# A change to a kernel

A Trainium2 kernel in raw Bass. Each change is traced through the code before it is run; then its result is given, and at the end why.

## The inputs

From the reference program:

~~~python
D_MODEL = 4096
BATCH = 1
SEQ = 256
DEPTH = 1
HEAD_DIM = 128
W_A = D_MODEL // 4
W_B = D_MODEL // 2
W_C = D_MODEL - W_A - W_B
D_MIX = W_A + W_B + W_C
H_A = W_A // HEAD_DIM
DQK_A = HEAD_DIM // 2
DV_A = HEAD_DIM
GATE_CAP = 15.0
H_B = W_B // HEAD_DIM
HKV_B = 4
Q_LORA = 896
IDX_H = 16
IDX_D = 64
TOPK = 256
QBLK = 128
H_C = W_C // HEAD_DIM
DK_C = HEAD_DIM
DV_C = HEAD_DIM
CONV_K = 4
CHUNK = 64
EPS = 1e-6
IN_SPLITS = (H_A * DQK_A, H_A * DQK_A, W_A, H_A, H_A, W_A, W_A,
             Q_LORA, HKV_B * HEAD_DIM, HKV_B * HEAD_DIM, IDX_D, IDX_H, W_B,
             3 * W_C, H_C, H_C, W_C)
N_IN = sum(IN_SPLITS)
kernel_name = "hymba_style_mlstm_dsa_gdn_hybrid"
_drawn_inputs = setup_inputs
def setup_inputs(seed: int = 0) -> dict:
    key = jax.random.key(seed)
    ks = jax.random.split(key, 18)
    f32 = jnp.float32
    L = DEPTH
    def nrm(k, shape, scale):
        return scale * jax.random.normal(k, shape, f32)
    x = jax.random.normal(ks[0], (BATCH, SEQ, D_MODEL), f32)
    norm_g = 1.0 + nrm(ks[1], (L, D_MODEL), 0.02)
    w_in = nrm(ks[2], (L, D_MODEL, N_IN), D_MODEL ** -0.5)
    w_out = nrm(ks[3], (L, D_MIX, D_MODEL), D_MIX ** -0.5)
    m_ib = nrm(ks[4], (L, H_A), 0.1)
    m_fb = 3.0 + nrm(ks[5], (L, H_A), 0.5)
    m_norm_g = 1.0 + nrm(ks[6], (L, W_A), 0.02)
    a_cq_g = 1.0 + nrm(ks[7], (L, Q_LORA), 0.02)
    a_wuq = nrm(ks[8], (L, Q_LORA, W_B), Q_LORA ** -0.5)
    a_wuqi = nrm(ks[9], (L, Q_LORA, IDX_H * IDX_D), Q_LORA ** -0.5)
    a_qn_g = 1.0 + nrm(ks[10], (L, HEAD_DIM), 0.02)
    a_kn_g = 1.0 + nrm(ks[11], (L, HEAD_DIM), 0.02)
    a_ki_g = 1.0 + nrm(ks[12], (L, IDX_D), 0.02)
    a_ki_b = nrm(ks[13], (L, IDX_D), 0.02)
    d_conv_w = nrm(ks[14], (L, CONV_K, 3 * W_C), CONV_K ** -0.5)
    d_a_log = jnp.log(jax.random.uniform(ks[15], (L, H_C), f32, 1.0, 16.0))
    dt = jnp.exp(jax.random.uniform(ks[16], (L, H_C), f32, math.log(1e-3), math.log(1e-1)))
    d_dt_bias = dt + jnp.log(-jnp.expm1(-dt))
    d_norm_g = 1.0 + nrm(ks[17], (L, DV_C), 0.02)
    return {"x": x, "norm_g": norm_g, "w_in": w_in, "w_out": w_out,
            "m_ib": m_ib, "m_fb": m_fb, "m_norm_g": m_norm_g,
            "a_cq_g": a_cq_g, "a_wuq": a_wuq, "a_wuqi": a_wuqi, "a_qn_g": a_qn_g,
            "a_kn_g": a_kn_g, "a_ki_g": a_ki_g, "a_ki_b": a_ki_b,
            "d_conv_w": d_conv_w, "d_a_log": d_a_log, "d_dt_bias": d_dt_bias, "d_norm_g": d_norm_g}
def setup_inputs(seed=0):
    import zlib
    import numpy as np
    out = dict(_drawn_inputs(seed))
    spreads = {}
    factors = {'norm_g': 3.459,
     'm_ib': 8.0,
     'm_norm_g': 8.0,
     'a_cq_g': 7.461,
     'a_qn_g': 8.0,
     'a_kn_g': 8.0,
     'a_ki_g': 7.654,
     'a_ki_b': 8.0,
     'd_norm_g': 8.0}
    for name, (base, spread) in spreads.items():
        noise = np.random.default_rng([zlib.crc32(name.encode()), seed]).standard_normal(out[name].shape)
        drawn = base * np.exp(spread * noise) if base else spread * noise
        out[name] = jnp.asarray(drawn.astype(out[name].dtype))
    for name, factor in factors.items():
        out[name] = (out[name] * factor).astype(out[name].dtype)
    return out
~~~

## The kernel

This version passes the check below. Parts that the changes do not touch are left out, as marked.

~~~python
from contextlib import ExitStack
import concourse.bass as bass
from concourse import mybir
F32 = mybir.dt.float32
F32R = mybir.dt.float32r
BF16 = mybir.dt.bfloat16
ALU = mybir.AluOpType
ACT = mybir.ActivationFunctionType
AX_X = mybir.AxisListType.X
P = 128
D = 4096
SEQ = 256
M = SEQ // P
KT = D // P
HEAD = 128
W_A, W_B, W_C = D // 4, D // 2, D // 4
H_A, H_B, H_C = W_A // HEAD, W_B // HEAD, W_C // HEAD
# ... lines 18 to 28 left out
BIG = 3.3e38
C_AQ = 0
C_AK = C_AQ + H_A * DQK
C_AV = C_AK + H_A * DQK
C_AI = C_AV + W_A
C_AO = C_AI + 2 * H_A
C_AZ = C_AO + W_A
C_BCQ = C_AZ + W_A
C_BK = C_BCQ + Q_LORA
C_BV = C_BK + HKV * HEAD
C_BKI = C_BV + HKV * HEAD
C_BZ = C_BKI + IDX_D + IDX_H
C_CQKV = C_BZ + W_B
C_CB = C_CQKV + 3 * W_C
C_CZ = C_CB + 2 * H_C
N_IN = C_CZ + W_C
G_AI, G_AF, G_CB, G_CA, G_KI, G_WI, G_W = 0, 8, 16, 24, 32, 96, 112
R_NORM, R_CQ, R_QN, R_KN, R_KIG, R_KIB, R_MN, R_DN, R_N = 0, 32, 39, 40, 41, 42, 43, 51, 52
N_TAP = CONV_K * 3 * W_C // P
CH = 3 * W_C // P
RAW_BUFS = 4
SPLIT_BUFS = 4
AHEAD = SPLIT_BUFS - 1
X_AHEAD = 2
NX = KT // 2
X_PARTS = [(0, SEQ), (SEQ, 512)] + [(q, q + 512) for q in range(512, D, 512)]
RSQRT = 1597463007.0
NEWTON = 3
LEVELS = 7
UNITS = [(hg, m) for hg in range(H_C // 4) for m in range(M)]
USES = {"par": 2, "gt": 2, "gb": 1, "kx": 1, "conv": 1, "cn": 1, "ca": 2, "cg": 2, "ct": 1, "cm": 1, "cu": 1, "cv": 1,
        "ck": 1, "cs": 1, "cr": 1, "co": 2, "bt": 1, "bkt": 2, "bit": 2, "bsc": 2, "bqt": 2, "bs": 1, "bp": 1,
        "bo": 1, "at": 2, "ae": 2, "ap": 1, "yt": 1}
def plan():
    wide = 2
    blocks = []
    def block(kind, arg, operand, kts, per, width, matrix, col):
        blocks.append(dict(kind=kind, arg=arg, operand=operand, kts=kts, per=per, width=width, matrix=matrix,
                           col=col))
    full = list(range(KT))
    def project(kind, arg, col, width=512):
        block(kind, arg, "h", full, wide, width, "w_in", col)
    for j in range(6):
        project("conv", j, C_CQKV + 512 * j)
    project("gates", 512, C_BCQ + 512, Q_LORA - 512 + G_W)
    for j in range(2):
        project("silu", W_A + W_B + 512 * j, C_CZ + 512 * j)
    project("cq", 0, C_BCQ)
    project("bkv", 0, C_BK)
    project("bkv", 512, C_BV)
    for j in range(4):
        project("silu", W_A + 512 * j, C_BZ + 512 * j)
    for j in range(2):
        block("bi", j, "cq", list(range(QKT)), wide, 512, "wuqi", 512 * j)
    for j in range(4):
        project(("ao", "az")[j // 2], 512 * (j % 2), (C_AO, C_AZ)[j // 2] + 512 * (j % 2))
        block("bq", j, "cq", list(range(QKT)), wide, 512, "wuq", 512 * j)
    project("aqk", 0, C_AQ)
    project("aqk", 1, C_AK)
    project("av", 0, C_AV)
    project("av", 1, C_AV + 512)
    kt_a = W_A // P
    for n in range(D // 512):
        block("out1", n, "y", full[kt_a:], wide, 512, "w_out", 512 * n)
    for n in range(D // 512):
        block("out2", n, "y", full[:kt_a], wide, 512, "w_out", 512 * n)
    chunks, last = [], []
    for b, blk in enumerate(blocks):
        for i in range(0, len(blk["kts"]), blk["per"]):
            chunks.append((b, blk["kts"][i:i + blk["per"]]))
        last.append(len(chunks) - 1)
    woven = [[] for _ in chunks]
    def end(kind, arg=0):
        return next(last[b] for b, x in enumerate(blocks) if x["kind"] == kind and x["arg"] == arg)
    def weave(at, pieces, every=1):
        for piece in pieces:
            woven[at] += [] if piece is None else piece if isinstance(piece, list) else [piece]
            at += every
        return at
    for b, x in enumerate(blocks):
# ... lines 109 to 117 stand in the diff
    for u, (hg, m) in enumerate(UNITS):
# ... lines 119 to 146 stand in the diff
        for i, (name, arg) in enumerate(slot):
            slot[i] = (name, arg, use)
            order[name] = order.get(name, 0) + 1
            use += USES.get(name, 0)
    return blocks, chunks, last, woven, use
def hybrid_kernel(nc, x, norm_g, w_in, w_out, m_ib, m_fb, m_norm_g, a_cq_g, a_wuq, a_wuqi, a_qn_g, a_kn_g,
                  a_ki_g, a_ki_b, d_conv_w, d_a_log, d_dt_bias, d_norm_g, out):
    blocks, chunks, last, woven, _ = plan()
    U0 = NX + 1
    matrix = {
        "w_in": w_in[0].rearrange("(kt p) n -> p kt n", p=P),
        "w_out": w_out[0].rearrange("(kt p) n -> p kt n", p=P),
        "wuq": a_wuq[0].rearrange("(kt p) n -> p kt n", p=P),
        "wuqi": a_wuqi[0].rearrange("(kt p) n -> p kt n", p=P),
    }
    x_dram = x[0].rearrange("(m p) d -> p m d", p=P)
    out_dram = out[0].rearrange("(m p) d -> p m d", p=P)
    with ExitStack() as ctx:
        def sb(name, shape, dt=F32, stack=ctx):
            return stack.enter_context(nc.sbuf_tensor(name, shape, dt))
        def sem(name):
            return ctx.enter_context(nc.semaphore(name))
        def region(names):
            with ExitStack() as stack:
                return [sb(n, s, d, stack) for n, s, d in names]
        acc = [[ctx.enter_context(nc.psum_tensor(f"acc{b}{m}", [P, 512], F32)) for m in range(M)] for b in range(2)]
        mix = [ctx.enter_context(nc.psum_tensor(f"mix{b}", [P, 512], F32)) for b in range(4)]
        op_hi = sb("op_hi", [P, KT, SEQ], F32R)
        op_lo = sb("op_lo", [P, KT, SEQ], F32R)
        w_raw = sb("w_raw", [P, RAW_BUFS, 1024])
        w_hi = sb("w_hi", [P, SPLIT_BUFS, 1024], F32R)
        w_lo = sb("w_lo", [P, SPLIT_BUFS, 1024], F32R)
        _, csq_hi, _, csq_lo = region([("y_0", [P, W_A + 1024], F32), ("csq_hi", [P, 2, 512], F32R),
                                       ("y_1", [P, D - 1024], F32), ("csq_lo", [P, 2, 512], F32R)])
        y = sb("y", [P, M, D])
        kv = sb("kv", [P, M, 1024])
        ident = sb("ident", [P, P])
        ones = sb("ones", [P, P], F32R)
        sel = sb("sel", [8, 8, P], F32R)
        level = sb("level", [P, LEVELS, P], BF16)
        tri = sb("tri", [P, 2, P], BF16)
        cap = sb("cap", [P, P], BF16)
        low = sb("low", [P, P], BF16)
        par = sb("par", [P, R_N + N_TAP])
        small = sb("small", [P, M, G_W])
        rows_r, = region([("rows_r", [8, 6, SEQ], F32R)])
        rows = sb("rows", [8, 6, SEQ])
        gcol = sb("gcol", [P, 9, 8])
        gder = sb("gder", [P, 6, 8])
        hcol = sb("hcol", [8, 8])
        eps = sb("eps", [P, 1])
        ssq = sb("ssq", [P, M, NX // M])
        rstd = sb("rstd", [P, M])
        newton = sb("newton", [P, 8])
        newton2 = sb("newton2", [P, 8])
        newton_act = sb("newton_act", [P, 1])
        st = sb("st", [P, 48])
        kiT = sb("kiT", [P, SEQ])
        xs, norm_in = region([("xs", [P, M, D], F32), ("norm_in", [P, P], F32)])
        _, par_in, tap_in = region([("xs_", [P, M, D + P], F32), ("par_in", [P, P], F32), ("tap_in", [P, P], F32)])
        cT, c_kb, c_gam, c_at, c_bt, c_u, c_v, c_kd = region(
            [("cT", [P, CH, SEQ], F32)] + [(n, [P, 4, P], F32) for n in
             ("c_kb", "c_gam", "c_at", "c_bt", "c_u", "c_v", "c_kd")])
        c_s = c_kd
        kdup = kv[:, 1, 512:512 + SEQ].rearrange("p (m d) -> p m d", m=M)
        cq_hi, cq_lo, qs, b_sq, b_qT, b_kT, sc, b_s, b_p, b_pT, top8 = region(
            [("cq_hi", [P, QKT, SEQ], F32R), ("cq_lo", [P, QKT, SEQ], F32R), ("qs", [P, M, 512], F32),
             ("b_sq", [P, 1024], F32), ("b_qT", [P, 4, SEQ], F32), ("b_kT", [P, HKV, SEQ], F32),
             ("sc", [P, 3 * P], F32), ("b_s", [P, 512], F32), ("b_p", [P, 512], F32),
             ("b_pT", [P, 4, P], F32), ("top8", [P, 8], F32)])
        a_s, a_qT, a_kT, a_v, a_m, a_p, a_h, a_sq, acc0 = region(
            [("a_s", [P, M, 512], F32), ("a_qT", [P, 4, SEQ], F32), ("a_kT", [P, 4, SEQ], F32),
             ("a_v", [P, M, H_A, HEAD + 1], F32), ("a_m", [P, 3 * P], F32), ("a_p", [P, 3 * P], F32),
             ("a_h", [P, M, P], F32), ("a_sq", [P, P], F32), ("acc0", [P, M, W_A], F32)])
        par_in_ready = sem("par_in_ready")
        norm_in_ready = sem("norm_in_ready")
        x_ready = [sem(f"x_ready{q}") for q in range(len(X_PARTS))]
        raw_ready = [sem(f"raw_ready{b}") for b in range(RAW_BUFS)]
        const_ready = sem("const_ready")
        pool_step = sem("pool_step")
# ... lines 227 to 277 left out
        def raw_dmas(c):
# ... lines 279 to 283 left out
            if blk["kind"] == "gates":
                g0 = blk["width"] - G_W
                return [(dst[:, :, g:g + w], src[:, :, col:col + w]) for g, col, w in
                        ((0, blk["col"], g0), (g0 + G_AI, C_AI, 2 * H_A), (g0 + G_CB, C_CB, 2 * H_C),
# ... lines 288 to 328 left out
        def _(sp):
# ... lines 330 to 341 left out
            for c in range(1, NX - 2):
# ... lines 343 to 355 left out
            for c in range(NX - 2, len(chunks)):
# ... lines 357 to 364 left out
        def _(pool):
# ... lines 366 to 397 left out
            wait_read(pool, "bo", (HKV - 1, 2))
            for n in range(D // 512):
                if 512 * n == W_A:
                    for i in range(12, 16):
                        wait_read(pool, "yt", i)
# ... lines 403 to 408 left out
        def _(pe):
# ... lines 410 to 413 left out
            def chunk(c):
# ... lines 415 to 427 left out
                for i, kt, ms in order:
# ... lines 429 to 431 left out
                    if blk["operand"] == "cq":
                        wait_read(pe, "bt", kt // 2)
                    if blk["kind"] in ("out1", "out2") and blk["arg"] == 0:
                        wait_read(pe, "yt", kt // 2)
# ... lines 436 to 473 left out
            def conv(i, use):
                wait_stored(pe, "conv", i // 2)
# ... lines 476 to 481 left out
            def cn(i, use):
# ... lines 483 to 535 left out
            def cv(u, use):
# ... lines 537 to 541 left out
            def ck(u, use):
# ... lines 543 to 547 left out
            def cs(u, use):
                hg, m = UNITS[u]
                wait_read(pe, "co", u - 1, 1)
                heads4(use, lambda a: cT[:, 8 + 4 * hg + a, m * P:m * P + P], lambda a: c_s[:, a, :])
            def cr(u, use):
                wait_read(pe, "cu", (u, LEVELS - 1))
                wait_read(pe, "cv" if UNITS[u][1] == 0 else "cs", u)
                heads4(use, lambda a: c_u[:, a, :], lambda a: c_v[:, a, :])
            def co(u, use):
                hg, m = UNITS[u]
                wait_read(pe, "cr", u)
                heads4(use, lambda a: c_bt[:, a, :], lambda a: c_v[:, a, :])
                if m == 0:
                    wait_read(pe, "ck", u)
# ... lines 562 to 564 left out
            def bt(i, use):
# ... lines 566 to 582 left out
            def bkt(_, use):
                pe.wait_ge(bk_norm, 2)
                turn8(use, kv[:, :, 0:512])
            def bit(j, use):
                wait_stored(pe, "bi", j)
                turn8(use, qs)
            def bsc(arg, use):
                j, p = arg
                wait_read(pe, "kx", 0)
                wait_read(pe, "bit", j, p // 2)
# ... lines 593 to 602 left out
            def bs(arg, use):
                g, v = arg
                for i in range(2):
                    wait_read(pe, "bkt", 0, i)
# ... lines 607 to 616 left out
            def bp(arg, use):
                g, v = arg
                pe.wait_ge(b_exp, 3 * g + v + 1)
                wait_emptied(pe, use)
                for i in range(4):
                    ins = turn(bank(use)[:, i * P:i * P + P], b_p[:, i * P:i * P + P])
                end_fill(ins, use)
            def bo(arg, use):
                g, v = arg
                wait_read(pe, "bp", arg)
                wait_emptied(pe, use)
                for i in range(4):
                    val = kv[:, 0 if v == 0 else i % 2, 512 + g * P:512 + g * P + P]
                    o = i if v == 0 else i // 2
                    ins = nc.tensor.matmul(bank(use)[:, o * P:o * P + P], b_pT[:, i, :], val,
                                           start=(v == 0 or i % 2 == 0), stop=(v == 0 or i % 2 == 1))
                end_fill(ins, use)
            def at(j, use):
                wait_stored(pe, "aqk", j)
                turn8(use, a_s)
            def ae(h, use):
                half = slice(64 * (h % 2), 64 * (h % 2) + 64)
                for i in range(2):
                    wait_read(pe, "at", 0, i)
                    wait_read(pe, "at", 1, i)
                for i in range(2):
                    wait_emptied(pe, use + i)
                    b = bank(use + i)
                    if i == 0:
                        ins = spread(b[:, 0:SEQ], h, rows_r[:, 0, :], rows_r[:, 1, :])
                    else:
                        nc.tensor.matmul(b[:, 0:SEQ], a_kT[half, h // 2, 0:P], a_qT[half, h // 2, :], start=True,
                                         stop=True)
                        ins = nc.tensor.matmul(b[:, SEQ:3 * P], a_kT[half, h // 2, P:SEQ],
                                               a_qT[half, h // 2, P:SEQ], start=True, stop=True)
                    end_fill(ins, use + i)
            def ap(h, use):
                wait_read(pe, "ae", h, 1)
                pe.wait_ge(a_one, 1)
                wait_stored(pe, "av", 1)
                wait_emptied(pe, use)
                w = HEAD + 1
                b = bank(use)
                nc.tensor.matmul(b[:, 0:w], a_p[:, 0:P], a_v[:, 0, h, :], start=True, stop=True)
                nc.tensor.matmul(b[:, 256:256 + w], a_p[:, P:2 * P], a_v[:, 0, h, :], start=True, stop=False)
                end_fill(nc.tensor.matmul(b[:, 256:256 + w], a_p[:, 2 * P:3 * P], a_v[:, 1, h, :], start=False,
                                          stop=True), use)
            def yt(i, use):
                if i < 4:
                    pe.wait_ge(a_y, H_A)
                elif i < 12:
                    wait_read(pe, "bo", (HKV - 1, 2))
                else:
                    pe.wait_ge(c_y, len(UNITS))
                wait_emptied(pe, use)
                for j in range(2):
                    for m in range(M):
                        ins = turn(bank(use)[:, j * SEQ + m * P:j * SEQ + m * P + P],
                                   y[:, m, (2 * i + j) * P:(2 * i + j) * P + P])
                end_fill(ins, use)
            def par_columns(_, use):
                pe.wait_ge(par_in_ready, PAR_DMAS)
                wait_emptied(pe, use)
                end_fill(turn(bank(use)[:, 0:R_N - R_CQ], par_in[0:R_N - R_CQ, :], R_N - R_CQ), use)
                wait_emptied(pe, use + 1)
                end_fill(turn(bank(use + 1)[:, 0:N_TAP], tap_in[0:N_TAP, :], N_TAP), use + 1)
            pieces = dict(par=par_columns, gt=gt, gb=gb, kx=kx, conv=conv, cn=cn, ca=ca, cg=cg, ct=ct, cm=cm, cu=cu, cv=cv, ck=ck,
                          cs=cs, cr=cr, co=co, bt=bt, bkt=bkt, bit=bit, bsc=bsc, bqt=bqt, bs=bs, bp=bp, bo=bo,
                          at=at, ae=ae, ap=ap, yt=yt)
            def x_columns(i):
                use = 1 + i
                pe.wait_ge(x_ready[i if i < 2 else i // 2 + 1], 16)
                wait_emptied(pe, use)
                for j in range(2):
                    for m in range(M):
                        ins = turn(bank(use)[:, j * SEQ + m * P:j * SEQ + m * P + P],
                                   xs[:, m, (2 * i + j) * P:(2 * i + j) * P + P])
                end_fill(ins, use)
            pe.wait_ge(const_ready, 1)
            pe.wait_ge(norm_in_ready, 16)
            end_fill(turn(bank(0)[:, 0:R_CQ], norm_in[0:R_CQ, :], R_CQ), 0)
            for i in range(X_AHEAD):
# ... lines 699 to 706 stand in the diff
                    if name in pieces:
                        pieces[name](arg, U0 + use)
        @block.scalar
        def _(act):
            steps = [0]
            func = nc.scalar.activation
            def step(ins):
                steps[0] += 1
                ins.then_inc(act_step, 1)
                act.wait_ge(act_step, steps[0])
            def done_bank(ins, use):
                ins.then_inc(emptied[use % 4], 1)
            def split_hi(c):
                act.wait_ge(raw_ready[c % RAW_BUFS], raw_count(c))
                if c >= SPLIT_BUFS:
                    d = c - SPLIT_BUFS
                    b = chunks[d][0]
                    if d == last[b]:
                        act.wait_ge(acc_ready, b + 1)
                    else:
                        act.wait_ge(split_used, d + 1 - b)
                n = len(chunks[c][1]) * blocks[chunks[c][0]]["width"]
                func(split_ap(w_hi, c), w_raw[:, c % RAW_BUFS, 0:n], ACT.Copy).then_inc(hi_ready, 1)
            def evac(b, _):
                blk = blocks[b]
                kind, arg, w = blk["kind"], blk["arg"], blk["width"]
                if kind in ("out1", "out2"):
                    return
                act.wait_ge(rstd_ready, 1)
                act.wait_ge(acc_ready, b + 1)
                if kind in ("silu", "ao", "az"):
                    for m in range(M):
                        dst = acc[b % 2][m][:] if kind == "az" else y[:, m, arg:arg + 512]
                        ins = func(dst, acc[b % 2][m][:], ACT.Sigmoid if kind == "ao" else ACT.Silu,
                                   scale=rstd[:, m:m + 1])
                        if m == 0:
                            step(ins)
                    ins.then_inc(az_ready if kind == "az" else acc_read[b % 2], 1)
                    return
                for m in range(M):
                    src = acc[b % 2][m][:, 0:w]
                    if kind == "gates":
                        func(small[:, m, :], src[:, w - G_W:w], ACT.Copy, scale=rstd[:, m:m + 1])
                        dst, src = y[:, m, arg:arg + w - G_W], src[:, 0:w - G_W]
                    elif kind == "conv":
                        dst = conv_stage(arg)[:, m, :]
                    elif kind == "cq":
                        dst = y[:, m, 0:w]
                    elif kind == "bkv":
                        dst = kv[:, m, arg:arg + w]
                    elif kind in ("bi", "bq"):
                        dst = qs[:, m, :]
                    elif kind == "aqk":
                        dst = a_s[:, m, :]
                    else:
                        dst = a_v[:, m, 4 * arg:4 * arg + 4, 0:HEAD]
                        src = src.rearrange("p (h d) -> p h d", h=4)
                    if kind in ("bi", "bq"):
                        ins = func(dst, src, ACT.Copy)
                    else:
                        ins = func(dst, src, ACT.Copy, scale=rstd[:, m:m + 1])
                    if m == 0:
                        step(ins)
                ins.then_inc(acc_read[b % 2], 1)
            def gt(_, use):
                wait_filled(act, use)
                act.wait_ge(head_ready, 1)
                b = bank(use)
                func(rows[:, 0, :], b[0:8, 0:SEQ], ACT.Tanh, bias=hcol[:, 4:5], scale=1 / GATE_CAP).then_inc(g_act, 1)
                done_bank(func(rows[:, 1, :], b[0:8, SEQ:2 * SEQ], ACT.Tanh, bias=hcol[:, 5:6],
                               scale=1 / GATE_CAP), use)
                act.wait_ge(emptied[use % 4], use // 4 + 1)
                func(rows[:, 1, :], rows[:, 1, :], ACT.Exp, scale=-GATE_CAP)
                wait_filled(act, use + 1)
                b = bank(use + 1)
                func(rows[:, 3, :], b[0:8, 0:SEQ], ACT.Exp, scale=-1.0).then_inc(g_act, 1)
                ins = func(rows[:, 2, :], b[0:8, SEQ:2 * SEQ], ACT.Identity, bias=hcol[:, 3:4])
                done_bank(ins, use + 1)
                act.wait_ge(emptied[(use + 1) % 4], (use + 1) // 4 + 1)
                func(rows[:, 1, :], rows[:, 1, :], ACT.Ln, bias=1.0).then_inc(g_act, 1)
# ... lines 787 to 803 left out
            def conv(i, use):
# ... lines 805 to 811 left out
                wait_read(act, "conv", i)
                t = cT[:, 2 * i:2 * i + 2, :].rearrange("p c t -> p (c t)")
                func(t, t, ACT.Silu).then_inc(conv_ready, 1)
            def csq(i, use):
# ... lines 816 to 819 left out
                if i >= 2:
                    wait_filled(act, use_of["cn", i - 2])
                func(csq_hi[:, i % 2, :], c_square(i), ACT.Copy).then_inc(c_sq, 1)
            def cn(i, use):
                wait_filled(act, use)
                done_bank(func(c_norm(i), bank(use)[:], ACT.Ln, bias=eps[:]), use)
            def ce(i, use):
                wait_read(act, "cn", i)
# ... lines 828 to 840 left out
            def cv(u, use):
# ... lines 842 to 847 left out
            def ck(u, use):
# ... lines 849 to 854 left out
            def cr(u, use):
                wait_filled(act, use)
                done_bank(func(c_v[:].rearrange("p a b -> p (a b)"), bank(use)[:], ACT.Copy), use)
            def co(u, use):
# ... lines 859 to 868 left out
                wait_read(act, "co", u)
                func(c_gam[:].rearrange("p a b -> p (a b)"), c_at[:].rearrange("p a b -> p (a b)"),
                     ACT.Square).then_inc(c_osq, 1)
            def bn(_, use):
# ... lines 873 to 879 left out
            def bt(i, use):
# ... lines 881 to 890 left out
            def bkn(_, use):
# ... lines 892 to 897 left out
            def bkt(_, use):
# ... lines 899 to 902 left out
            def bit(j, use):
# ... lines 904 to 907 left out
            def bsc(arg, use):
# ... lines 909 to 921 left out
            def bs(arg, use):
# ... lines 923 to 929 left out
            def bp(arg, use):
                wait_filled(act, use)
                done_bank(func(b_pT[:].rearrange("p a b -> p (a b)"), bank(use)[:], ACT.Copy), use)
            def at(j, use):
# ... lines 934 to 938 left out
            def ae(h, use):
                wait_read(act, "ae", h)
# ... lines 941 to 949 left out
            def yt(i, use):
# ... lines 951 to 957 left out
            pieces = dict(evac=evac, gt=gt, g2=g2, g4=g4, gb=gb, gs=gs, conv=conv, csq=csq, cn=cn, ce=ce, ca=ca, ct=ct, cv=cv,
                          ck=ck, cr=cr, co=co, bn=bn, bt=bt, bkn=bkn, bqn=bqn, bkt=bkt, bit=bit, bsc=bsc, bqt=bqt,
                          bs=bs, bp=bp, at=at, ae=ae, ap=ap, yt=yt)
# ... lines 961 to 977 left out
            for c in range(AHEAD):
                if c < X_AHEAD:
                    x_hi(c)
                split_hi(c)
            for c in range(len(chunks)):
                if c + AHEAD < len(chunks):
                    split_hi(c + AHEAD)
                if c + X_AHEAD < NX:
                    x_hi(c + X_AHEAD)
                if c < NX - 1:
                    x_square(c)
                    if c == NX - 2:
# ... lines 990 to 998 left out
        def _(dve):
# ... lines 1000 to 1121 left out
            def conv(i, use):
# ... lines 1123 to 1132 left out
            def csq(i, use):
# ... lines 1134 to 1182 left out
            def cs(u, use):
                hg, m = UNITS[u]
                wait_filled(dve, use)
                wait_read(dve, "cv", u)
# ... lines 1187 to 1191 left out
            def co(u, use):
# ... lines 1193 to 1195 left out
                wait_read(dve, "co", u, 1)
# ... lines 1197 to 1202 left out
            def cy(u, use):
# ... lines 1204 to 1210 left out
            def bn(_, use):
# ... lines 1212 to 1216 left out
            def bt(i, use):
# ... lines 1218 to 1236 left out
            def bkn(_, use):
# ... lines 1238 to 1240 left out
            def bsc(arg, use):
                j, p = arg
                for s in range(2):
                    h = 8 * j + 2 * p + s
                    wait_read(dve, "bsc", arg, s)
# ... lines 1246 to 1290 left out
            def bs(arg, use):
# ... lines 1292 to 1302 left out
            def bo(arg, use):
# ... lines 1304 to 1312 left out
            def at(j, use):
                if j == 0:
                    vec.memset(a_v[:, :, :, HEAD:HEAD + 1], 1.0).then_inc(a_one, 1)
            def ae(h, use):
# ... lines 1317 to 1334 left out
            def ay(h, use):
# ... lines 1336 to 1344 left out
            def yt(i, use):
# ... lines 1346 to 1360 left out
            pieces = dict(par=par_columns, evac=evac, g1=g1, g3=g3, gb=gb, gs=gs, kn=kn, kr=kr, kd=kd, kx=kx, conv=conv, csq=csq, ce=ce, ca=ca, cg=cg, cm=cm, cu=cu, cs=cs,
                          co=co, cy=cy, bn=bn, bt=bt, bkn=bkn, bqn=bqn, bsc=bsc, btk=btk, bts=bts, bs=bs, bo=bo, at=at, ae=ae, ap=ap, ay=ay,
                          yt=yt)
# ... lines 1364 to 1375 left out
            for c in range(AHEAD):
                if c < X_AHEAD:
                    x_lo(c)
                split_lo(c)
            for c in range(len(chunks)):
                if c + AHEAD < len(chunks):
                    split_lo(c + AHEAD)
                if c + X_AHEAD < NX:
                    x_lo(c + X_AHEAD)
                if c == NX - 1:
                    dve.wait_ge(ss_ready, NX)
# ... lines 1387 to 1412 left out
~~~

## The check

Each version is built for the chip and then run in the instruction-level simulator with its race detector on. The run must end, and the outputs must be finite and agree with the reference within bounds. A version can fail by a data race, a semaphore race, a deadlock, NaN or inf, wrong values, a read of memory that it has not written, or a refusal by the build. The simulator fills memory that was never written with NaN and refuses most reads of bytes that still belong to an earlier tile. The race detector takes semaphore waits and drains, with what follows from them, as order. Queue order serves between TensorE's matmuls and transposes, except in the row-tile case below; on another engine it does not order a compute instruction's write after an earlier compute instruction's read, whatever the distance. It also counts as data races, when nothing orders them, two engines on one PSUM bank and 32-partition quadrant, reads included; two matmuls from different row tiles of one tiling mode into one bank and quadrant; and two Pool instructions in which different Q7 cores both read or both write the same 16 partitions, the cores being counted from each operand's start partition. A wait on an engine's compute instruction covers its earlier compute instructions. Most reads of SBUF or PSUM bytes last written under another tensor's name are refused, padding included.

## Change 1, to the kernel above

~~~diff
--- before.py
+++ after.py
@@ -109,9 +109,10 @@
         woven[last[b]].append(("evac", b))
     woven[NX - 1].append(("par", 0))
     for j in range(6):
-        at = weave(end("conv", j) + 2, [("conv", 2 * j), ("conv", 2 * j + 1)], 6)
-    for i in range(10):
-        at = weave(at, [([("csq", i)] if i < 8 else []) + ([("cn", i - 2)] if i > 1 else [])])
+        at = weave(end("conv", j) + 2, [[("conv", 2 * j), ("conv", 2 * j + 1)]], 6)
+    for i in range(0, 10, 2):
+        at = weave(at, [[piece for k in (i, i + 1) for piece in
+                         ([("csq", k)] if k < 8 else []) + ([("cn", k - 2)] if k > 1 else [])]], 2)
     g_end = weave(max(at, end("gates", 512) + 2), [(name, 0) for name in ("gt", "g1", "g2", "g3", "g4", "gb", "gs")], 2)
     at = max(weave(at + 1, [("ce", i) for i in range(8)]), g_end)
     weave(at + 4, [("kn", 0), ("kr", 0), ("kd", 0), ("kx", 0)], 3)
@@ -119,28 +120,33 @@
         at = weave(at, [("ca", u), None, ("cg", u), None])
         for lv in range(1, LEVELS):
             at = weave(at, [("ct", (u, lv)), ("cm", (u, lv)), ("cu", (u, lv))])
-        at = weave(at, [("cv", u), ("ck", u) if m == 0 else ("cs", u), ("cr", u), ("co", u), ("cy", u), None])
+        at = weave(at, [[("cv", u), ("ck", u) if m == 0 else ("cs", u)], None, ("cr", u), ("co", u), ("cy", u), None])
     at = max(at, end("bkv", 512) + 1)
-    at = weave(at, [("bn", 0), None, None, ("bkn", 0), None, None] + [("bt", i) for i in range(4)] + [("bkt", 0)])
+    at = weave(at, [("bn", 0), None, None, ("bkn", 0), None, None] + [[("bt", 0), ("bt", 1)], None, [("bt", 2), ("bt", 3)], None,
+                                                                          ("bkt", 0)])
     assert at <= end("silu", W_A + 512 * 3) + 1, (at, end("silu", W_A + 512 * 3))
-    at = weave(end("bi", 0) + 1, [("bit", 0)] + [("bsc", (0, p)) for p in range(4)])
-    at = weave(max(at, end("bi", 1) + 1), [("bit", 1)] + [("bsc", (1, p)) for p in range(4)])
+    for j in range(2):
+        at = weave(max(at, end("bi", j) + 1), [("bit", j), [("bsc", (j, 0)), ("bsc", (j, 1))], None,
+                                               [("bsc", (j, 2)), ("bsc", (j, 3))], None])
     for m in range(M):
         at = weave(at, [("btk", (m, i)) for i in range(0, TOPK // 8, 3 - m)] + [("bts", (m, 0)), ("bts", (m, 1))])
     assert at <= end("bq", 0) + 1, (at, end("bq", 0))
     for g in range(HKV):
         at = weave(end("bq", g) + 1, [("bqn", g), None, None, ("bqt", g)])
         for v in range(3):
-            at = weave(at, [("bs", (g, v)), None, ("bp", (g, v)), ("bo", (g, v))])
+            at = weave(at, [[("bo", (g, v - 1)), ("bs", (g, v))] if v else ("bs", (g, v)), None, ("bp", (g, v))])
+        at = weave(at, [("bo", (g, 2))])
     assert at <= end("aqk", 0) + 1, (at, end("aqk", 0))
     weave(end("aqk", 0) + 1, [("at", 0)])
     weave(end("aqk", 1) + 1, [("at", 1)])
     first = end("av", 0) + 1
-    weave(first + 4, [("yt", i) for i in range(4, 16)])
+    weave(first + 5, [[("yt", i), ("yt", i + 1)] for i in range(4, 16, 2)], 2)
     at = end("av", 1) + 2
     for h in range(H_A):
-        at = weave(at, [("ae", h), None, None, ("ap", h), None, None, ("ay", h), None])
-    at = weave(at + 1, [("yt", i) for i in range(4)], 2)
+        at = weave(at, [[("ap", h - 1), ("ae", h)] if h else ("ae", h), None, None, None,
+                        [("ay", h - 1)] if h else None, None, None])
+    at = weave(at, [("ap", H_A - 1), None, None, ("ay", H_A - 1), None])
+    at = weave(at + 1, [[("yt", i), ("yt", i + 1)] for i in range(0, 4, 2)], 3)
     assert at <= end("out1", 7), (at, end("out1", 7))
     use, order = 0, {}
     for slot in woven:
@@ -699,8 +705,9 @@
                 x_columns(i)
             for c in range(len(chunks)):
                 chunk(c)
-                if c + X_AHEAD < NX:
+                if c % 2 == 0 and c + X_AHEAD < NX:
                     x_columns(c + X_AHEAD)
+                    x_columns(c + X_AHEAD + 1)
                 if c == NX:
                     pe.wait_ge(const_ready, 2)
                 for name, arg, use in woven[c]:
~~~

### Trace

1. The diff, in order.
 - conv: pairs `2j, 2j+1` share a slot (mix banks, `cT`).
 - csq/cn: two per slot, every second slot (`csq_hi`, `csq_lo`).
 - cv and ck/cs share a slot, with a None after (`c_kd`, `c_s`).
 - bt: two pairs (`cq_hi`, `cq_lo`).
 - bit/bsc: bsc in pairs (`qs`, `b_qT`).
 - bs/bp/bo: `bo(g, v-1)` shares a slot with `bs(g, v)` (`b_p`, `b_pT`).
 - yt 4..15: pairs from `first + 5`, every 2 (`op_hi`, `op_lo`).
 - ae/ap/ay: `ap(h-1)` and `ae(h)` share a slot, `ay(h-1)` four later (`a_p`, `a_h`, `a_sq`).
 - yt 0..3: pairs, every 3.
 - PE: `x_columns` in pairs after even chunks.

2. List handling. `weave` has `piece if isinstance(piece, list) else [piece]`, so nested lists extend the slot. The closing loop of `plan` numbers `use` in slot order, so PE, ScalarE and VectorE still agree on bank `use % 4`.

3. `x_columns`. NX = 16. The prologue gives columns 0 and 1; c = 0 gives 2, 3; c = 6 gives 8, 9; c = 12 gives 14, 15; c = 14 fails `14 + 2 < 16`. Each column comes once, in use order 1..16.
 Can column c+3 block PE too early? Its use is c+4, so its bank last held use c, column c-1. ScalarE issues `x_hi(c-1)` in trip c-3 or the prologue, ahead of anything needing a later chunk. For c = 0, use 4 follows use 0, the norm columns filled first. The wait `x_ready[i // 2 + 1]` gives index 2 for both i = 2 and 3, index 8 for 14 and 15: no later DMA part is demanded. In trip c, `split_hi(c + AHEAD)` waits at most for chunk c-1, which PE has issued. No cycle shows.

4. conv over `xs`. Conv block 0 ends at chunk 15, so conv(0) and conv(1) both sit in slot 17; conv(1) was in 23. `cT[:, 2:4, :]` covers floats 512..1023 of the aliased region, `xs` data of m = 0. Are readers still live? Column 15 was filled after chunk 12, and VectorE passed `dve.wait_ge(ss_ready, NX)` at c = 15, before slot 17. PE's conv also has `wait_stored(pe, "conv", i // 2)`. The earlier position is still behind the reads of `xs`.

5. csq/cn. Call the end of conv block 5 E. The conv weave now returns E+8, and csq fills slots 8, 10, 12, 14, 16, returning E+18. The comprehension yields csq k, cn k-2, csq k+1, cn k-1: the old order. ScalarE's csq(i) waits for the fill of cn(i-2); PE's fill needs square i-2, already issued, and an emptied older bank. That chain only looks backwards. Conv 11 is at E+2, ahead of csq 0 at E+8. `csq_hi` overlays y columns 2048..3071 of m = 0 and `csq_lo` the same of m = 1. The gates evacuation at E+16 writes only 512..895 and the first silu at E+32 writes 3072..3583, so neither meets them.

6. Shift of gates and units. Gates end at E+16, so gt starts at max(18, 18) = 18; it was 24. ce occupies 19..26, g_end is 32, units start at 32, and kn..kx are at 36, 39, 42, 45: the same interleave, six slots earlier. kx at 45 precedes the bkv evacuation at 96 that replaces `kdup` in `kv`. Each unit remains 4 + 18 + 6 = 28 slots. Within it the order is cv, ck/cs, cr, co, cy as before; cr still has its waits on cv or cs.

7. bn and bt. Four units end at 144; bn 0 is at 144, the bt pairs at 150 and 152, bkt at 154, return 155. The assertion limit is E+161. Adjacent bt pieces keep their order, and `wait_emptied` limits PE to four uses. The bi chunks start at 161 and still have `wait_read(pe, "bt", kt // 2)`.

8. bit/bsc. With bi 0 ending at e, bit 0 is at e+1, bsc pairs at e+2 and e+4, then `at` is e+6: the old value. The evacuation of bi 1 into `qs` is first in slot e+4, as before, after bit 0. Two bsc need four banks, which come free in order because ScalarE and VectorE consume the earlier ones first. The btk start is unchanged.

9. bs/bp/bo. Sequence: bs0, bp0, bo0, bs1, bp1, bo1, bs2, bp2, bo2: the old order exactly, 14 slots instead of 16. Could ScalarE overwrite `b_pT` under `bo(g, 0)`? `bp(g, 1)` does `wait_filled(act, use)`, and that PE fill follows bo(g, 0); the Trainium skill says matmuls start and complete in program order. The end, bq end + 15, is below the aqk limit.

10. yt 4..15 replaces the operand that av block 1 is still reading. av chunk k is in slot first + k and reads kt 2k, 2k+1; yt(i) replaces the same kt. Old yt(i) sat in slot first + i, behind that chunk on PE. New: pair (4, 5) in first+5, behind chunk 5; pair (8, 9) in first+9; pair (14, 15) in first+15, behind chunk 15. `first + 5` is exactly the start that keeps the second of each pair behind its chunk. PE runs `chunk(c)` before `woven[c]`, so the fill that consumers await follows the last read. out1 follows at first+16 with `wait_read(pe, "yt", kt // 2)`.

11. ae/ap/ay is the one real reordering: ae0, ap0, ae1, ay0, ap1, ae2, ay1, and finally ap7, ay7. PE banks: ae0 u, u+1; ap0 u+2; ae1 u+3, u+4; ap1 u+5; ae2 u+6. ae1's second use needs u, consumed in ae0. ae2 needs ap0's bank; even if ay0 released it, ay0 is three slots earlier. No cycle.
 Can ae1 overwrite what ay0 reads? `a_m`, `a_p`, `a_h`, `a_sq` are single buffers. By their names ae fills `a_m` and `a_p`, and ap precedes ae(h+1) as before, so the `a_p` read by PE in ap(h) keeps its old protection. `a_h` and `a_sq` would next be written in ap(h+1), still after ay(h). Those VectorE and ScalarE lines are left out; a shared scratch in `st` or `newton` between ae and ay cannot be excluded, but nothing printed shows one.

12. yt 0..3. The loop takes 56 slots from av end + 2, then 5 more; yt pairs stand at 64 and 67, and `at` is av end + 70, below out1 end at + 96. PE waits for `a_y >= H_A`, and out2 waits for each yt.

13. Weighing. No new operand, tensor or semaphore appears; the other hunks preserve piece order. The riskiest printed access is yt into `op_hi` under av 1, closed by `weave(first + 5, ...)`, which places each pair behind the chunk of its second member. The remaining doubt is hidden ae or ay scratch. The forecast is a pass.

Verdict before the run: it passes the check (chance of passing: 80 in 100).

### Result

The version passed the check. It also gave the right result on a Trainium2 chip.

## Why change 1 passed

A near version failed with a data race:

~~~text
RaceCondition: Single-core race (core 0)
WRITE(op_hi) without proper synchronization with prior op READ(op_hi) which is PE instruction #5566, but this WRITE is only synchronized with PE instructions through #5564.
Prior Instruction I-7841 :  PE Matmult out=[dt.float32@acc10_set:[[512, 128], [1, 512]]] in=[dt.float32r@w_lo_set+1024:[[4096, 128], [1, 512]], dt.float32r@op_hi_set+2560:[[8192, 128], [1, 128]]] start_tensor_calc=False stop_tensor_calc=False tile_size=(128, 128) tile_position=(0, 0) 
[cut]
~~~

From that version to this one:

~~~diff
--- before.py
+++ after.py
@@ -141,5 +141,5 @@
     weave(end("aqk", 1) + 1, [("at", 1)])
     first = end("av", 0) + 1
-    weave(first + 4, [[("yt", i), ("yt", i + 1)] for i in range(4, 16, 2)], 2)
+    weave(first + 5, [[("yt", i), ("yt", i + 1)] for i in range(4, 16, 2)], 2)
     at = end("av", 1) + 2
     for h in range(H_A):
~~~

It holds because each `yt` pair is woven behind the av chunk that last reads the `op_hi` columns it replaces.

`yt(i)` replaces kt 2i and 2i+1, and chunk k of `("av", 1)`, in slot `first + k`, reads kt 2k and 2k+1. With `weave(first + 5, ...)` and a step of 2, pair (4, 5) stands in slot first+5, pair (14, 15) in first+15. PE runs `chunk(c)` before `woven[c]`, so the bank fill that a consumer awaits follows the chunk's matmuls. The Trainium skill says matmuls complete in program order, so that wait covers the reads.

With `first + 4`, pair (4, 5) was issued after chunk 4, while chunk 5 still had to read kt 10 and 11. The message shows this: `op_hi_set+2560` is 2560 / 256 = kt 10, m = 0. `acc10` and `w_lo_set+1024` fit: `("av", 1)` is block 29, and its chunk 5 is chunk 397, split slot 1. The printed part of the message does not name the writing instruction; it is likely the copy of `yt(5)`. It was ordered only through PE #5564, short of the read at #5566.

The passing kernel before the change had one `yt(i)` per slot from `first + 4`, which put `yt(5)` in first+5. The deciding rule, a wait reaching past the last read, comes from code and message.

The trace in hindsight. The forecast was right, and step 10 decided it, with correct slots and the right reason. Two statements are false. Step 11's "the one real reordering" and step 13's "the other hunks preserve piece order" overlook the gates evacuation. It is first in slot E+16. Before the change, `csq` 2 to 7 stood in E+16 to E+21, after it; now all eight stand in E+8 to E+14, ahead of it. The memory argument of step 5 covers that move, since of y the evacuation writes only columns 512..895. Later evacuations are passed too. The shift of step 6 takes `g4`, `gb`, `gs` and `ce` 7 from behind the silu evacuation in E+32 to ahead of it, and `bo(g, 2)` moves from slot bq end + 16, behind the evacuation there, to bq end + 14. No step argues these moves; the pass settles them for this version. Step 11 rests on left-out lines for `a_m`, `a_h`, `a_sq` and any scratch shared by `ae` and `ay`; the pass, with the right chip result, settles that doubt for this version.

To carry over. When pieces that overwrite an operand in place are grouped into one slot, place the group behind the last reader of its last member; the start that suited single pieces leaves the second member one chunk early.
